# A change to a kernel

A Trainium2 kernel in raw Bass. Each change is traced through the code before it is run; then its result is given, and at the end why.

## The inputs

From the reference program:

~~~python
D_MODEL = 2048
BATCH = 1
SEQ = 512
DEPTH = 2
DEC_BATCH = 8
DEC_SEQ = 4
PAST_LEN = 2048
PAGE_SIZE = 128
N_META = 16
N_A_LAYERS = DEPTH // 2
N_B_LAYERS = DEPTH - N_A_LAYERS
GLA_HEADS = 4
GLA_KEY_DIM = D_MODEL // 2
GLA_VAL_DIM = D_MODEL
GLA_DK = GLA_KEY_DIM // GLA_HEADS
GLA_DV = GLA_VAL_DIM // GLA_HEADS
GATE_RANK = 16
GATE_LOGIT_NORM = 16.0
GLA_CHUNK = 64
GLA_IN_WIDTH = 2 * GLA_KEY_DIM + 2 * GLA_VAL_DIM + GATE_RANK
HEAD_DIM = 64
N_Q_HEADS = D_MODEL // HEAD_DIM
N_KV_HEADS = 8
GROUP = N_Q_HEADS // N_KV_HEADS
Q_WIDTH = N_Q_HEADS * HEAD_DIM
KV_WIDTH = N_KV_HEADS * HEAD_DIM
WINDOW = 128
BLOCK = 128
RMS_EPS = 1e-6
NEG_INF = -1e30
kernel_name = 'yoco_gla_swa_sink_step'
_drawn_inputs = setup_inputs
def setup_inputs(seed: int = 0) -> dict:
    key = jax.random.key(seed)
    ks = jax.random.split(key, 20)
    def nrm(k, shape, scale):
        return jax.random.normal(k, shape, jnp.float32) * scale
    win = min(WINDOW, PAST_LEN)
    return {
        'x_prompt': nrm(ks[0], (BATCH, SEQ, D_MODEL), 1.0),
        'x_sample': nrm(ks[1], (DEC_BATCH, DEC_SEQ, D_MODEL), 1.0),
        'state_gla': nrm(ks[2], (N_A_LAYERS, DEC_BATCH, GLA_HEADS, GLA_DK, GLA_DV), 1.0),
        'cache_k_win': nrm(ks[3], (DEC_BATCH, win, N_KV_HEADS, HEAD_DIM), 1.0),
        'cache_v_win': nrm(ks[4], (DEC_BATCH, win, N_KV_HEADS, HEAD_DIM), 1.0),
        'meta_tokens': nrm(ks[5], (N_META, D_MODEL), 1.0),
        'norm_a': 1.0 + nrm(ks[6], (N_A_LAYERS, D_MODEL), 0.02),
        'w_in_a': nrm(ks[7], (N_A_LAYERS, D_MODEL, GLA_IN_WIDTH), D_MODEL ** -0.5),
        'w_gk2_a': nrm(ks[8], (N_A_LAYERS, GATE_RANK, GLA_KEY_DIM), GATE_RANK ** -0.5),
        'b_gk2_a': nrm(ks[9], (N_A_LAYERS, GLA_KEY_DIM), 0.02),
        'onorm_a': 1.0 + nrm(ks[10], (N_A_LAYERS, GLA_DV), 0.02),
        'w_out_a': nrm(ks[11], (N_A_LAYERS, GLA_VAL_DIM, D_MODEL), GLA_VAL_DIM ** -0.5),
        'norm_kv': 1.0 + nrm(ks[12], (D_MODEL,), 0.02),
        'w_kv': nrm(ks[13], (D_MODEL, 2 * KV_WIDTH), D_MODEL ** -0.5),
        'norm_b': 1.0 + nrm(ks[14], (N_B_LAYERS, D_MODEL), 0.02),
        'w_in_b': nrm(ks[15], (N_B_LAYERS, D_MODEL, 2 * Q_WIDTH), D_MODEL ** -0.5),
        'sinks_b': nrm(ks[16], (N_B_LAYERS, N_Q_HEADS), 1.0),
        'w_out_b': nrm(ks[17], (N_B_LAYERS, Q_WIDTH, D_MODEL), Q_WIDTH ** -0.5),
        'norm_f': 1.0 + nrm(ks[18], (D_MODEL,), 0.02),
    }
def setup_inputs(seed=0):
    import zlib
    import numpy as np
    out = dict(_drawn_inputs(seed))
    spreads = {}
    factors = {'b_gk2_a': 6.489,
     'onorm_a': 5.239,
     'norm_kv': 2.926,
     'norm_b': 8.0,
     'sinks_b': 64.0,
     'norm_f': 8.055}
    for name, (base, spread) in spreads.items():
        noise = np.random.default_rng([zlib.crc32(name.encode()), seed]).standard_normal(out[name].shape)
        drawn = base * np.exp(spread * noise) if base else spread * noise
        out[name] = jnp.asarray(drawn.astype(out[name].dtype))
    for name, factor in factors.items():
        out[name] = (out[name] * factor).astype(out[name].dtype)
    return out
~~~

## The kernel

This version passes the check below. Parts that the changes do not touch are left out, as marked.

~~~python
import numpy as np
import concourse.bass as bass
from concourse import mybir
from contextlib import ExitStack
FP32 = mybir.dt.float32
FP16 = mybir.dt.float16
I32 = mybir.dt.int32
BF16 = mybir.dt.bfloat16
ALU = mybir.AluOpType
ACT = mybir.ActivationFunctionType
AX = mybir.AxisListType
P = 128
DM = 2048
NK = DM // P
SEQ, META, DB, DT = 512, 16, 8, 4
SMP = DB * DT
EXT = SMP + META
TOK = SEQ + EXT
HALF = TOK // 2
LIVE = SEQ + SMP
HALF_B = LIVE // 2
NT = SEQ // P
NB = NT + 1
HEADS, DK, DV = 4, 256, 512
KT, VT = DK // P, DV // P
RANK = 16
GN = 16.0
KV = 8
NORM_STEPS = 16
AR_WORDS = 22296
GRP = 4
HD = 64
EPS = 1e-6
# ... lines 34 to 50 left out
MAGIC = 0x5F3759DF
HI_EXP = 0x7F800000
X_MAX = 2.0 ** 10
W_MAX = 2.0 ** 15
def first(x):
    return isinstance(x, int) and x == 0
def head_unit_at(h, j):
    k = j - 2
    return U_HEAD * h + j, U_HEAD // 2 * h + j // 2, USES * h + k + 1 + (0 if k < 7 else 1 if k == 7 else 2)
# ... lines 60 to 65 left out
def consts_array():
    parts, where, at = [], {}, 0
# ... lines 68 to 103 left out
class Tally:
    def __init__(self, sem, base=0):
        self.sem, self.base, self.n = sem, base, 0
    def inc(self, ins):
        ins.then_inc(self.sem, 1)
        self.n += 1
    @property
    def value(self):
        return self.base + self.n
    def link(self, eng, ins):
        self.inc(ins)
        eng.wait_ge(self.sem, self.value)
def yoco_kernel(nc, I, OUTS):
    ctx = ExitStack()
    _, where = consts_array()
    with ctx:
        def sb(name, shape, dt=FP32):
            return ctx.enter_context(nc.sbuf_tensor(name, shape, dt))
        def sem(name):
            return ctx.enter_context(nc.semaphore(name))
        def sems(name, n):
            return [sem(f"{name}{k}") for k in range(n)]
        H = sb("H", [P, NK, TOK])
        O = sb("O", [P, NK, TOK])
        W = sb("W", [P, WR, NK, P])
        CST = sb("CST", [P, max(b for _, b in where.values())])
        ones = sb("ones", [P, P])
        RB = sb("RB", [P, TOK])
        GV = sb("GV", [P, 76])
        SK = sb("SK", [P, 4 * KV])
        SKR = sb("SKR", [P, KV])
        small = sb("small", [P, 72])
        wjunk = sb("wjunk", [P, DM], mybir.dt.bfloat16)[:]
# ... lines 137 to 139 left out
        undo = sb("undo", [P, 3, 4])
        GS = sb("GS", [P, 3])
        OS = sb("OS", [P, KV])
        out_fix = sb("out_fix", [P, 4])
        step = sb("step", [P, 3, 3])
# ... lines 145 to 147 left out
        ident = C("ident")
        G_A, G_KV, G_B, G_F, B_GK, G_O = 0, 16, 32, 48, 64, 72
        AR = sb("AR", [P, AR_WORDS])
        top = [0]
        def take(shape):
            n = int(np.prod(shape))
            v = AR[:, top[0]:top[0] + n]
            top[0] += n
            assert top[0] <= AR_WORDS, top
            if len(shape) == 2:
                v = v.rearrange("p (a b) -> p a b", a=shape[0])
            if len(shape) == 3:
                v = v.rearrange("p (a b c) -> p a b c", a=shape[0], b=shape[1])
            return v
# ... lines 162 to 168 stand in the diff
        sx = take([P])
        top[0] = 0
        Dd = take([2, KT * TOK])
        Dd = [Dd[:, n, :].rearrange("p (a b) -> p a b", a=KT) for n in range(2)]
        Tt = take([2, KT * TOK])
        Tt = [Tt[:, n, :].rearrange("p (a b) -> p a b", a=KT) for n in range(2)]
# ... lines 175 to 182 left out
        TH = take([2, TOK])
        att, attx = take([NT, P]), take([EXT])
        S = take([KT, DV])
# ... lines 186 to 191 stand in the diff
        glr = take([TOK])
        gk2 = take([DK])
        el = take([KT, NT + DB + 1])
# ... lines 195 to 202 left out
        to = take([4, TOK])
# ... lines 204 to 217 left out
        PP = [ctx.enter_context(nc.psum_tensor(f"PP{n}", [P, 2, 512], FP32)) for n in range(2)]
        BS = ctx.enter_context(nc.psum_tensor("BS", [P, 2, 512], FP32))
        B0, B1 = BS[:, 0, :], BS[:, 1, :]
        B2, B3 = [ctx.enter_context(nc.psum_tensor(f"B{n}", [P, 512], FP32)) for n in (2, 3)]
# ... lines 222 to 238 stand in the diff
        g_act, decay_exp = sem("g_act"), sem("decay_exp")
        d_ready, e_ready, t_ready = sem("d_ready"), sem("e_ready"), sem("t_ready")
        scores_done, scores_kept, attx_ready = sem("scores_done"), sem("scores_kept"), sem("attx_ready")
# ... lines 242 to 267 left out
        COLS = [slice(t * P, (t + 1) * P) for t in range(NT)] + [slice(SEQ, TOK)]
# ... lines 269 to 273 left out
        def PV(k, half=HALF):
# ... lines 275 to 277 left out
        def bank4(b, w=P):
            return b[:, 0:4 * w].rearrange("p (a n) -> p a n", a=4)
# ... lines 280 to 285 left out
        def over(ap, n, axis=1):
            shape = list(ap.shape)
# ... lines 288 to 292 left out
        def parts(buf, n):
            v = buf[:, n, :].bitcast(FP16)
            return v[:, 0:TOK], v[:, TOK:2 * TOK]
# ... lines 296 to 301 left out
        def alone(eng):
            eng.sem_inc(passed, 1)
        ss_c, ms_c, lg_c, rs_c, nt_c = (small[:, 40 + 5 * k:45 + 5 * k] for k in range(5))
        eps_c = small[:, 65:66]
# ... lines 306 to 325 stand in the diff
                elif not (isinstance(u, int) and u < 2):
# ... lines 327 to 338 stand in the diff
            w_out_a = I["w_out_a"][0].rearrange("(k p) n -> p k n", p=P)
            for n in range(NK):
                if n < 2:
                    sp.wait_ge(w_ready, 2 * (U_KV - 2 + n) + 2)
                elif n < 4:
                    sp.wait_ge(proj_done, NK + OUT_A - 3 + n)
                else:
                    sp.wait_ge(proj_done, NK + OUT_A + n - 3)
                sp.dma_start(W[:, n % WR, 0:K_A, :], w_out_a[:, 0:K_A, n * P:(n + 1) * P]).then_inc(w_in[n % WR], 16)
            for j in range(WR):
                sp.wait_ge(proj_done, NK + OUT_A + 12 + j + 1)
# ... lines 350 to 363 left out
        def _(pe):
            mm = nc.tensor.matmul
            def transpose(out, in_):
# ... lines 367 to 389 stand in the diff
                    pe.wait_ge(pp_free[j % 2], freed)
# ... lines 391 to 420 stand in the diff
                for k in range(*ks):
                    if k % (NK // 2) == 0:
                        pe.wait_ge(w_ready, 2 * u + 1 + 2 * k // NK)
                    if k == 0:
                        pe.wait_ge(pp_free[j % 2], 8 + half + use // 2)
# ... lines 426 to 428 left out
                    if fresh is not None:
                        pe.wait_ge(h_ready, fresh + k + 1)
# ... lines 431 to 541 left out
            def ext_base(i):
                pe.wait_ge(o_kept, 5 * i + 4)
                for v in range(VT):
                    last = mm(B0[:, v * EXT:(v + 1) * EXT], Vx[0:EXT, v * P:(v + 1) * P], attx[0:EXT, :],
                              start=(v == 0), stop=False, skip_group_check=True)
# ... lines 547 to 552 stand in the diff
                    pe.wait_ge(smp_new, 2 * DB * i + 2 * GRP)
                for j in range(GRP):
# ... lines 555 to 569 left out
            def seq_state(i, u):
# ... lines 571 to 576 left out
                for a, bank in enumerate((B2, B3)):
                    rows = slice(SMP * a, SMP * (a + 1))
                    last = mm(bank[:], kdm[rows, p, kt * P:(kt + 1) * P], Vs[rows, :], start=True, stop=True)
                last.then_inc(smp_u, 1)
            def out_early(a, b):
                for f in range(a, b):
# ... lines 583 to 591 left out
                    if k == K_A - 1:
                        last.then_inc(proj_done, 1)
            def head_step(i, h, more):
                rec, proj = i is not None, h is not None
                def piece(n, parts):
                    a, b = n * (NK // parts), (n + 1) * (NK // parts)
                    if proj:
                        head_unit(h, a // NK, (a % NK, (b - 1) % NK + 1), more)
                    else:
# ... lines 601 to 606 stand in the diff
                    elif rec:
                        kd_rows(i)
# ... lines 609 to 751 left out
            def group_step(i, g):
                att_, proj = i is not None, g is not None
# ... lines 754 to 802 left out
            for t in range(NT + 1):
                n = LIVE_WID[t]
                last = mm(B0[0:n, 2 * t:2 * t + 2], acc[:, LIVE_COLS[t]], ones[:, 0:2], start=True, stop=True)
            last.then_inc(ms_done, 1)
        @block.scalar
# ... lines 808 to 826 stand in the diff
                    act.wait_ge(block_summed, at[0] - 1)
                alone(act)
                x = W[:, j % 2].rearrange("p k n -> p (k n)")
                A(wjunk, x, ACT.Square, accum_out=WSUM[:, j % 2:j % 2 + 1]).then_inc(w_summed, 1)
            def unit_high(at, j):
                act.wait_ge(w_step, 6 * at[0] + 4)
                if not first(at[0]) and not (isinstance(at[0], int) and at[0] == 1):
                    act.wait_ge(proj_done, NK + at[2])
                for c in range(2):
                    ks = slice(c * NK // 2, (c + 1) * NK // 2)
                    A(w_parts(j % 2)[0][:, ks], W[:, j % 2, ks], ACT.Copy, scale=SCL[:, j % 4, 0:1]).then_inc(w_hi, 1)
            def prepare(at_fn, base, j, last=False):
                unit_high(at_fn(*base, j), j)
                if not last:
                    unit_sum(at_fn(*base, j + 1), j + 1)
            def prepare_high(at_fn, base, j):
                unit_high(at_fn(*base, j), j)
# ... lines 844 to 870 stand in the diff
                if after is not None:
                    act.wait_ge(*after)
                A(halves(o[:, 0:2 * cols]), PV(j, cols), ACT.Copy, scale=unscale(j))
                A(halves(th[:, j % 2, 0:2 * cols]), PV(j, cols), ACT.Tanh, scale=unscale(j, 2)).then_inc(pp_free[j % 2], 1)
# ... lines 875 to 938 left out
            def head_step(i, h, more):
                rec, proj = i is not None, h is not None
# ... lines 941 to 943 left out
                for n in range(8):
# ... lines 945 to 948 left out
                    if rec:
# ... lines 950 to 952 left out
                            end_decay(i)
                        elif n == 7:
# ... lines 955 to 962 stand in the diff
                    if proj and t % 2:
                        prepare_sum(head_unit_at, (h,), 6 + t // 2)
# ... lines 965 to 982 left out
                if proj:
                    prepare(head_unit_at, (h,), 11, last=not more)
                    q_tile(h, 0)
                    if more:
# ... lines 987 to 992 stand in the diff
            head_step(HEADS - 1, None, False)
            def squares(half, base):
                with act.Fori(0, NK // 4) as i:
                    for j in range(4):
                        act.wait_ge(pp_free[j % 2], 8 + half + 2 * i + j // 2 + 1)
                        if j >= 2:
                            act.wait_ge(acc_done, base + 4 * i + j - 1)
                        A(sqa[:, j % 2, :], tile(H, 4 * i + j), ACT.Square).then_inc(sq_a, 1)
                    act.wait_ge(acc_done, base + 4 * i + 4)
# ... lines 1002 to 1063 left out
            def group_step(i, g):
                att_, proj = i is not None, g is not None
# ... lines 1066 to 1083 left out
                if att_:
# ... lines 1085 to 1087 left out
                    A(wjunk[:, 0:2 * LIVE].rearrange("p (a n) -> p a n", a=2), o, ACT.Square,
                      accum_out=OS[:, ds(i, 1)]).then_inc(o_summed, 1)
# ... lines 1090 to 1096 left out
            def out_tiles(i, more=True):
                for j in range(4):
# ... lines 1099 to 1105 left out
                    A(xg[:, j % 2, 0:LIVE], x2[:, j % 2, 0:LIVE], ACT.Copy,
                      scale=GV[:, ds(G_F + 4 * i + j, 1)]).then_inc(xg_ready, 1)
# ... lines 1108 to 1115 left out
            for t in (1, 3):
                act.wait_ge(n_dve, 7)
                A(YR[:, t, :], YR[:, t, :], ACT.Copy, scale=rs_c[:, t:t + 1]).then_inc(y_scaled, 1)
        @block.vector
        def _(dve):
            V = nc.vector
            TT, TS, STT = V.tensor_tensor, V.tensor_scalar, V.scalar_tensor_tensor
            V.memset(ones[:], 1.0)
            V.memset(eps_c, EPS)
            V.memset(small[:, 40:65], 1.0).then_inc(setup, 1)
            dve.wait_ge(setup, 1)
            def newton(y, x, tmp, tally):
                tally.link(dve, TT(tmp, y, y, ALU.mult))
# ... lines 1129 to 1146 stand in the diff
                tally.link(dve, TS(half.bitcast(I32), x.bitcast(I32), 1, None, ALU.logical_shift_right))
                tally.link(dve, TS(guess.bitcast(I32), half.bitcast(I32), -1, MAGIC, ALU.mult, ALU.add))
                tally.link(dve, TS(out.bitcast(I32), guess.bitcast(I32), HI_EXP, None, ALU.bitwise_and))
# ... lines 1150 to 1155 stand in the diff
            scale_of(GS[:], B3[:, 64:67], step[:, 0, :], step[:, 1, :], step[:, 2, :], X_MAX, gt)
            gt.link(dve, V.reciprocal(undo[:, :, 0], GS[:]))
            for k, f in ((1, 1.0), (2, 0.5), (3, 1 / 16)):
                gt.link(dve, TS(undo[:, :, k], undo[:, :, 0], f, None, ALU.mult))
# ... lines 1160 to 1169 stand in the diff
                dve.wait_ge(block_summed, u + 1)
                t = Tally(w_step, 6 * u)
                x, half, guess = (step[:, k, 0:1] for k in range(3))
                scale_of(SCL[:, j % 4, 0:1], total, x, half, guess, W_MAX, t)
                t.link(dve, V.reciprocal(x, SCL[:, j % 4, 0:1]))
                t.link(dve, TS(SCL[:, j % 4, 1:4], undo[:, norm, 1:4], x, None, ALU.mult))
            def unit_low(at, j, halves_=(0, 1)):
                for c in halves_:
                    ks = slice(c * NK // 2, (c + 1) * NK // 2)
                    high, low = w_parts(j % 2)
                    dve.wait_ge(w_hi, 2 * at[0] + c + 1)
                    STT(out=low[:, ks], in0=W[:, j % 2, ks], scalar=SCL[:, j % 4, 0:1], in1=high[:, ks], op0=ALU.mult,
                        op1=ALU.subtract).then_inc(w_ready, 1)
# ... lines 1183 to 1208 stand in the diff
                    op1=ALU.mult).then_inc(gate_done, 1)
            def head_gate(h, j):
                gate(tile(O, VT * h + j), TH, j, (pp_free[j % 2], 8 + 7 * h + j // 2 + 1))
            def head_v_keep(h, j):
                dve.wait_ge(vmain_done, 4 * h + j + 1)
                V.tensor_copy(Vn[:, :, j * P:(j + 1) * P], bank4(B1)).then_inc(vmain_kept, 1)
            def head_v_ext(h, j, after):
# ... lines 1216 to 1219 left out
                V.tensor_copy(Vx[0:EXT, j * P:(j + 1) * P], B1[0:EXT, 0:P]).then_inc(vn_kept, 1)
# ... lines 1221 to 1353 left out
            def head_step(i, h, more):
                rec, proj = i is not None, h is not None
                def prepare(j, part):
                    if part == 0:
                        unit_scale(head_unit_at(h, j), j, 0)
                    unit_low(head_unit_at(h, j), j, (part,))
# ... lines 1360 to 1370 left out
                for n in range(8):
                    if rec:
# ... lines 1373 to 1381 left out
                            end_qk(i)
                        elif n == 6:
                            take_scores(i, 7)
# ... lines 1385 to 1392 stand in the diff
                for t in range(NT):
                    if rec:
# ... lines 1395 to 1462 left out
            for j in range(8):
# ... lines 1464 to 1469 left out
                if j < 4:
# ... lines 1471 to 1473 left out
                    TS(halves(kdup[HD:P, 2 * j + 1, :]), PV(j)[HD:P], un, None, ALU.mult).then_inc(pp_free[j % 2], 1)
                elif j > 4:
                    v_keep(4 * HEADS, j - 5, Wn, Wx)
            dve.wait_ge(h_ready, 3 * NK)
# ... lines 1478 to 1484 stand in the diff
                    src = qB[a:a + HD, r // 2, SEQ:SEQ + SMP].rearrange("p (s t) -> p s t", t=DT)
                    V.tensor_copy(diag_view(Qz, DT * r, DT)[0:HD], src).then_inc(qz_ready, 1)
# ... lines 1487 to 1555 left out
            def group_step(i, g):
                att_, proj = i is not None, g is not None
# ... lines 1558 to 1569 left out
                for n in range(8):
# ... lines 1571 to 1578 left out
                    if proj:
                        at = group_unit_at(g, n // 2 + 1)
# ... lines 1581 to 1599 left out
            x, half, guess = (step[:, k, 0:1] for k in range(3))
# ... lines 1601 to 1635 left out
            for t in (0, 2, 4):
                n = LIVE_WID[t]
                TS(YR[0:n, t, :], YR[0:n, t, :], rs_c[0:n, t:t + 1], None, ALU.mult).then_inc(y_scaled_v, 1)
        @block.gpsimd
# ... lines 1640 to 1645 stand in the diff
                src = I["state_gla"][0, s].rearrange("h (k p) v -> h p k v", p=P)
                src = src[h] if isinstance(h, int) else src[ds(h, 1)].rearrange("h p k v -> (h p) k v")
                alone(pool)
                G.dma_start(S0[:, s % SR, :, :], src).then_inc(s0_in[s % SR], 16)
            def store_state(h, s):
                dst = OUTS[3][0, s].rearrange("h (k p) v -> h p k v", p=P)
# ... lines 1652 to 1665 stand in the diff
                                ALU.mult).then_inc(kdm_ready, 1)
            def head_step(i, more):
                if more:
                    pool.wait_ge(proj_done, NK + USES * i + 10)
                    alone(pool)
                    G.dma_start(gk2[0:RANK, :], gk[:, ds(DK * (i + 1), DK)]).then_inc(gk2_in, 16)
                pool.wait_ge(vn_kept, 4 * i + 4)
                for a in range(2):
                    alone(pool)
                    G.dma_start(Vs[SMP * a:SMP * (a + 1), :], Vx[0:SMP, :]).then_inc(vs_in, 16)
# ... lines 1676 to 1712 left out
            def residual(base, src, dst, half, cols):
# ... lines 1714 to 1717 left out
                def body(i, more):
                    for j in range(4):
                        n = 4 * i + j
                        pool.wait_ge(pp_free[j % 2], 8 + half + 2 * i + j // 2 + 1)
                        if more and src is not None:
                            s_ = src[ds(n + 4, 1)].rearrange("a p n -> (a p) n")
# ... lines 1724 to 1734 left out
                        G.tensor_tensor(acc[:, 0:cols], acc[:, 0:cols], sqa[:, j % 2, 0:cols], ALU.add).then_inc(acc_done, 1)
                    pool.wait_ge(acc_done, base + 4 * i + 4)
# ... lines 1737 to 1740 left out
            pool.wait_ge(rb_ready, 2)
            G.memset(acc[:], 0.0).then_inc(acc_zero, 1)
            pool.wait_ge(acc_zero, 2)
            w = OUTS[6], OUTS[7]
            for c_, name in enumerate(("cache_k_win", "cache_v_win")):
# ... lines 1746 to 1752 stand in the diff
                alone(pool)
                G.dma_start(w[1][s, P - DT:P].rearrange("t k d -> t (k d)"),
                            Wx[DT * s:DT * (s + 1), :]).then_inc(win_out, 16)
            pool.wait_ge(kw_kept, 2)
            G.dma_start(OUTS[4][0].rearrange("w k d -> w (k d)"), kwin).then_inc(win_out, 16)
# ... lines 1758 to 1816 left out
def kernel(**inputs):
# ... lines 1818 to 1821 left out
    for name in _INS:
        a = np.ascontiguousarray(inputs[name])
        arrays[f"in_{name}"] = a
        ins[name] = nc.dram_tensor(f"in_{name}", a.shape, mybir.dt.from_np(a.dtype), kind="ExternalInput").ap()
    table, _ = consts_array()
    arrays["in_consts"] = table
    ins["consts"] = nc.dram_tensor("in_consts", table.shape, FP32, kind="ExternalInput").ap()
# ... lines 1829 to 1832 left out
~~~

## The check

Each version is built for the chip and then run in the instruction-level simulator with its race detector on. The run must end, and the outputs must be finite and agree with the reference within bounds. A version can fail by a data race, a semaphore race, a deadlock, NaN or inf, wrong values, a read of memory that it has not written, or a refusal by the build. The simulator fills memory that was never written with NaN and refuses most reads of bytes that still belong to an earlier tile.

## Change 1, to the kernel above

~~~diff
--- before.py
+++ after.py
@@ -162,7 +162,6 @@
         XR = take([5, DM])
         junk = take([DM])
         tn = junk[:, 0:3 * TOK].rearrange("p (a b) -> p a b", a=3)
-        xt = take([2, TOK])
         NV = take([P])
         nv_sq = take([3 * NK])
         diag = take([5, P])
@@ -186,6 +185,9 @@
         S0 = take([SR, KT, DV])
         o_sb = take([2, VT * P])
         wglr = o_sb[:, 0, 0:NK * RANK].rearrange("p (a b) -> p a b", a=NK)
+        lr_sel = o_sb[:, 0, NK * RANK:NK * RANK + RANK]
+        lr_parts = o_sb[:, 1, 0:2 * NK * RANK].bitcast(FP16).rearrange("p (s a b) -> p s a b", s=2, a=NK)
+        lr_sum = Tt[0].rearrange("p k n -> p (k n)")[:, 0:TOK]
         sq = take([VT * P])
         rr, ra, rv = take([P]), take([P]), take([P])
         kdR = take([DK])
@@ -222,17 +224,20 @@
         x0T = nc.dram_tensor("x0T", (NK, P, TOK), FP32, kind="Internal").ap()
         x1T = nc.dram_tensor("x1T", (NK, P, TOK), FP32, kind="Internal").ap()
         cst_in, x_in, vec_in = sem("cst_in"), sems("x_in", 5), sem("vec_in")
+        id_in, xe_done, xe_kept = sem("id_in"), sem("xe_done"), sem("xe_kept")
+        lr_summed, lr_kept = sem("lr_summed"), sem("lr_kept")
         w_in, w_staged = sems("w_in", WR), sems("w_staged", 2)
         w_summed, block_summed, w_step = sem("w_summed"), sem("block_summed"), sem("w_step")
         w_hi, w_ready = sem("w_hi"), sem("w_ready")
         o_summed, os_ready, os_done, os_step = sem("o_summed"), sem("os_ready"), sem("os_done"), sem("os_step")
         gs_ready, gs_done, gs_step = sem("gs_ready"), sem("gs_done"), sem("gs_step")
+        t_even, t_odd = sem("t_even"), sem("t_odd")
         t_ready_x, x_hi, glr_step, gate_done = sem("t_ready_x"), sem("x_hi"), sem("glr_step"), sem("gate_done")
         wglr_in, gk2_in = sem("wglr_in"), sem("gk2_in")
         proj_done, pp_free = sem("proj_done"), sems("pp_free", 2)
         setup, sink_rows, passed, stage_step = sem("setup"), sem("sink_rows"), sem("passed"), sem("stage_step")
         vecs_done, vecs_kept = sem("vecs_done"), sem("vecs_kept")
-        row_ss, rs_act, rs_dve = sem("row_ss"), sem("rs_act"), sem("rs_dve")
+        row_ss, rs_dve = sem("row_ss"), sem("rs_dve")
         diag_ready, bc_done, rb_ready = sem("diag_ready"), sem("bc_done"), sem("rb_ready")
         h_ready, x0_out, glr_kept = sem("h_ready"), sems("x0_out", 2), sem("glr_kept")
         th_ready, vtr_done, vn_kept = sem("th_ready"), sem("vtr_done"), sem("vn_kept")
@@ -306,20 +311,12 @@
         block = ctx.enter_context(nc.Block())
         @block.sync
         def _(sp):
-            sp.dma_start(CST[:], I["consts"]).then_inc(cst_in, 16)
+            sp.dma_start(CST[:, 0:P], I["consts"][:, 0:P]).then_inc(id_in, 16)
+            sp.dma_start(XR[0:SMP, NT, :], I["x_sample"].rearrange("b t d -> (b t) d")).then_inc(x_in[NT], 16)
+            sp.dma_start(XR[SMP:EXT, NT, :], I["meta_tokens"]).then_inc(x_in[NT], 16)
             for t in range(NT):
                 sp.dma_start(XR[:, t, :], I["x_prompt"][0, t * P:(t + 1) * P, :]).then_inc(x_in[t], 16)
-            sp.dma_start(XR[0:SMP, NT, :], I["x_sample"].rearrange("b t d -> (b t) d")).then_inc(x_in[NT], 16)
-            sp.dma_start(XR[SMP:EXT, NT, :], I["meta_tokens"]).then_inc(x_in[NT], 16)
-            rows = ((G_A, "norm_a", NK), (G_B, "norm_b", NK), (B_GK, "b_gk2_a", KT * HEADS), (G_O, "onorm_a", VT))
-            for at, name, n in rows:
-                sp.dma_start(NV[at:at + n, :], I[name].rearrange("a (n p) -> (a n) p", p=P)).then_inc(vec_in, 16)
-            for at, name in ((G_KV, "norm_kv"), (G_F, "norm_f")):
-                sp.dma_start(NV[at:at + NK, :], I[name].rearrange("(n p) -> n p", p=P)).then_inc(vec_in, 16)
-            sp.dma_start(small[0:1, 0:32], I["sinks_b"]).then_inc(vec_in, 16)
-            sp.dma_start(small[0:KV, 32:36], I["sinks_b"].rearrange("a (g r) -> (a g) r", r=GRP)).then_inc(vec_in, 16)
             w_in_a = I["w_in_a"][0].rearrange("(k p) n -> p k n", p=P)
-            sp.dma_start(wglr, w_in_a[:, :, 6144:6144 + RANK]).then_inc(wglr_in, 16)
             def weights(u, j, src, col, whole=None):
                 if whole is not None:
                     sp.wait_ge(proj_done, NK + whole)
@@ -327,12 +324,18 @@
                     sp.wait_ge(w_ready, 2 * u - 2)
                 alone(sp)
                 sp.dma_start(W[:, j % 2, :, :], src[:, :, ds(col, P)]).then_inc(w_staged[j % 2], 16)
+            def tables():
+                rest = I["consts"].shape[1]
+                sp.dma_start(CST[:, P:rest], I["consts"][:, P:rest]).then_inc(cst_in, 16)
+                sp.dma_start(wglr, w_in_a[:, :, 6144:6144 + RANK]).then_inc(wglr_in, 16)
             def head_weights(h):
                 kinds = [4096 + h * DV, 4096 + h * DV + P, 4096 + h * DV + 2 * P, 4096 + h * DV + 3 * P,
                          2048 + h * DV, 2048 + h * DV + P, 2048 + h * DV + 2 * P, 2048 + h * DV + 3 * P,
                          1024 + h * DK, 1024 + h * DK + P, h * DK, h * DK + P]
                 for j, col in enumerate(kinds):
                     weights(head_unit_at(h, j)[0], j, w_in_a, col)
+                    if first(h) and j == 1:
+                        tables()
             head_weights(0)
             with sp.Fori(1, HEADS) as h:
                 head_weights(h)
@@ -367,23 +370,20 @@
                 k = in_.shape[0]
                 b = in_.start_partition() if callable(in_.start_partition) else in_.start_partition
                 return nc.tensor.transpose(out, in_, CST[b:b + k, b:b + k])
-            pe.wait_ge(cst_in, 16)
-            pe.wait_ge(vec_in, 128)
-            pe.wait_ge(setup, 1)
-            transpose(B2[:, 0:76], NV[0:76, :])
-            mm(B3[:, 0:32], ones[0:1, :], small[0:1, 0:32], start=True, stop=True)
-            pe.wait_ge(sink_rows, 1)
-            mm(B3[:, 32:40], sx[0:KV, :], ident[0:KV, 0:KV], start=True, stop=True).then_inc(vecs_done, 1)
-            def x_tile(n):
-                if n >= 2:
-                    pe.wait_ge(pp_free[n % 2], n // 2)
-                for t in range(NT):
-                    if n == 0:
-                        pe.wait_ge(x_in[t], 16)
-                    transpose(PP[n % 2][:, 0, COLS[t]], XR[:, t, n * P:(n + 1) * P])
-                if n == 0:
-                    pe.wait_ge(x_in[NT], 32)
-                transpose(PP[n % 2][:, 1, 0:EXT], XR[0:EXT, NT, n * P:(n + 1) * P]).then_inc(proj_done, 0 + 1)
+            pe.wait_ge(id_in, 16)
+            pe.wait_ge(x_in[NT], 32)
+            for n in range(NK):
+                last = transpose(BS[:, n // 8, (n % 8) * EXT:(n % 8 + 1) * EXT], XR[0:EXT, NT, n * P:(n + 1) * P])
+                if n % 8 == 7:
+                    last.then_inc(xe_done, 1)
+            def x_rows(t):
+                pe.wait_ge(x_in[t], 16)
+                for b in range(4):
+                    if t:
+                        pe.wait_ge(pp_free[b // 2], 2 * (t - 1) + 2 if t == NT - 1 else 2 * (t - 1) + b % 2 + 1)
+                    for n in range(4 * b, 4 * b + 4):
+                        last = transpose(PP[b // 2][:, b % 2, (n % 4) * P:(n % 4 + 1) * P], XR[:, t, n * P:(n + 1) * P])
+                    last.then_inc(proj_done, 1)
             def block_sum(u, j, out, freed=None):
                 pe.wait_ge(w_summed, u + 1)
                 if freed is not None:
@@ -391,30 +391,45 @@
                 alone(pe)
                 top_half = WSUM[:].bitcast(BF16)[:, 2 * (j % 2) + 1:2 * (j % 2) + 2]
                 mm(out, ones[:].bitcast(BF16)[:, 1:2 * P:2], top_half, start=True, stop=True).then_inc(block_summed, 1)
-            def low_rank(k):
-                pe.wait_ge(t_ready_x, k + 1)
-                for c, b in enumerate((B2, B3)):
-                    last = mm(b[0:RANK, 0:HALF], wglr[:, k, :], tn[:, k % 3, c * HALF:(c + 1) * HALF], start=(k == 0),
-                              stop=(k == NK - 1))
-                last.then_inc(glr_step, 1)
+            x_rows(0)
+            pe.wait_ge(vec_in, 128)
+            pe.wait_ge(setup, 1)
+            transpose(B2[:, 0:76], NV[0:76, :])
+            mm(B3[:, 0:32], ones[0:1, :], small[0:1, 0:32], start=True, stop=True)
+            x_rows(1)
+            pe.wait_ge(sink_rows, 1)
+            mm(B3[:, 32:40], sx[0:KV, :], ident[0:KV, 0:KV], start=True, stop=True).then_inc(vecs_done, 1)
+            x_rows(2)
             pe.wait_ge(vecs_kept, 2)
             pe.wait_ge(gs_ready, 2)
             mm(B3[:, 64:67], ones[:], GS[:], start=True, stop=True).then_inc(gs_done, 1)
-            x_tile(0)
-            x_tile(1)
+            x_rows(3)
+            block_sum(0, 0, B2[:, 0:1])
+            pe.wait_ge(xe_kept, 2)
             pe.wait_ge(diag_ready, 5)
             for t in range(NT):
                 mm(B0[:, COLS[t]], ones[:], diag[:, t, :], start=True, stop=True)
             mm(B1[:, 0:EXT], ones[0:EXT, :], diag[0:EXT, NT, 0:EXT], start=True, stop=True).then_inc(bc_done, 1)
-            pe.wait_ge(wglr_in, 16)
-            for n in range(2, NK):
-                x_tile(n)
-                low_rank(n - 2)
-                if n == 6:
-                    pe.wait_ge(rb_ready, 1)
-                    block_sum(0, 0, B0[:, 0:1])
-            low_rank(NK - 2)
-            low_rank(NK - 1)
+            def low_rank_total():
+                pe.wait_ge(lr_summed, 1)
+                pe.wait_ge(rb_ready, 1)
+                mm(B0[:, 0:1], ones[:], OS[:, 0:1], start=True, stop=True).then_inc(gs_done, 1)
+            def low_rank():
+                pe.wait_ge(gs_ready, 3)
+                wide = 2 * RANK
+                for r in range(NK // 4):
+                    for w, s_, x_, e in ((0, r == 0, 0, False), (0, False, 1, False), (1, False, 0, r == NK // 4 - 1)):
+                        for c, b in enumerate((B2, B3)):
+                            for q in range(4):
+                                k = 4 * r + q
+                                last = mm(b[wide * q:wide * (q + 1), 0:HALF], lr_parts[:, w, k, :],
+                                          parts(H, k)[x_][:, c * HALF:(c + 1) * HALF], start=s_, stop=e)
+                last.then_inc(glr_step, 1)
+            def low_rank_join():
+                pe.wait_ge(lr_kept, 3)
+                for c, b in enumerate((B0, B1)):
+                    last = mm(b[0:RANK, 0:HALF], lr_sel, lr_sum[:, c * HALF:(c + 1) * HALF], start=True, stop=True)
+                last.then_inc(glr_step, 1)
             def project(at, j, use, half, src, fresh=None, ks=(0, NK), after=None, cols=HALF):
                 u = at[0]
                 w_high, w_low = w_parts(j % 2)
@@ -547,6 +562,7 @@
                 last.then_inc(extbase, 1)
             def seq_read(i, g):
                 if g == 0:
+                    pe.wait_ge(cst_in, 16)
                     pe.wait_ge(qs_ready, i + 1)
                     pe.wait_ge(s_ready, 10 * i + 10)
                 else:
@@ -601,6 +617,8 @@
                         out_early(a, b)
                 for n in range(8):
                     piece(n, 2)
+                    if first(h) and n in (1, 5, 7):
+                        (low_rank_total, low_rank, low_rank_join)[n // 3]()
                     if rec and n < 7:
                         scores(i, n)
                         n == 6 and scores(i, 7)
@@ -808,19 +826,19 @@
         def _(act):
             A = nc.scalar.activation
             act.wait_ge(setup, 1)
-            for t in range(NT + 1):
+            for s, t in enumerate((NT, 0, 1, 2, 3)):
                 n = WID[t]
                 act.wait_ge(x_in[t], 16 if t < NT else 32)
-                if t:
-                    act.wait_ge(row_ss, t)
+                if s:
+                    act.wait_ge(row_ss, s)
                 A(junk[0:n, :], XR[0:n, t, :], ACT.Square, accum_out=ss_c[0:n, t:t + 1]).then_inc(row_ss, 1)
-            act.wait_ge(rs_dve, 1)
-            A(lg_c, ms_c, ACT.Ln).then_inc(rs_act, 1)
-            act.wait_ge(rs_act, 1)
-            A(rs_c, lg_c, ACT.Exp, scale=-0.5).then_inc(rs_act, 1)
-            act.wait_ge(vecs_done, 1)
-            A(SK[:], B3[:, 0:32], ACT.Copy, scale=-1.0).then_inc(vecs_kept, 1)
-            A(SKR[:], B3[:, 32:40], ACT.Copy, scale=-1.0).then_inc(vecs_kept, 1)
+                if s == 3:
+                    act.wait_ge(vecs_done, 1)
+                    A(SK[:], B3[:, 0:32], ACT.Copy, scale=-1.0).then_inc(vecs_kept, 1)
+                    A(SKR[:], B3[:, 32:40], ACT.Copy, scale=-1.0).then_inc(vecs_kept, 1)
+            for b in (2, 3):
+                act.wait_ge(proj_done, 4 * NT - 3 + b)
+                nc.scalar.copy(O[:, 4 * b:4 * b + 4, COLS[3]], bank4(PP[1][:, b % 2, :])).then_inc(pp_free[1], 1)
             def unit_sum(at, j):
                 act.wait_ge(w_staged[j % 2], 16 * (at[1] + 1))
                 if not (isinstance(at[0], int) and at[0] < 2):
@@ -844,27 +862,36 @@
             def prepare_sum(at_fn, base, j):
                 unit_sum(at_fn(*base, j), j)
             def x_high(buf, src, n, base, cols=TOK):
-                act.wait_ge(t_ready_x, base + n + 1)
+                act.wait_ge(t_ready_x, base - NK + n + 1)
                 A(parts(buf, n)[0][:, 0:cols], src, ACT.Copy).then_inc(x_hi, 1)
-            for n in range(NK + 1):
-                if n < NK:
-                    act.wait_ge(proj_done, n + 1)
-                    if n >= 2:
-                        act.wait_ge(t_ready_x, n - 1)
-                        act.wait_ge(x0_out[n % 2], 16 * (n // 2))
-                    nc.scalar.copy(xt[:, n % 2, 0:SEQ], PP[n % 2][:, 0, :])
-                    nc.scalar.copy(xt[:, n % 2, SEQ:TOK], PP[n % 2][:, 1, 0:EXT]).then_inc(pp_free[n % 2], 1)
-                if n:
-                    x_high(H, tn[:, (n - 1) % 3, :], n - 1, 0)
-                if n == 4:
-                    unit_sum(head_unit_at(0, 0), 0)
-                if n == 8:
-                    prepare(head_unit_at, (0,), 0)
-            act.wait_ge(glr_step, NK)
-            for b in range(2):
-                act.wait_ge(x0_out[b], 8 * NK)
-            A(glr[0:RANK, 0:HALF], B2[0:RANK, 0:HALF], ACT.Copy, scale=undo[0:RANK, 0, 1:2]).then_inc(g_act, 1)
-            A(glr[0:RANK, HALF:TOK], B3[0:RANK, 0:HALF], ACT.Copy, scale=undo[0:RANK, 0, 1:2]).then_inc(glr_kept, 1)
+            unit_sum(head_unit_at(0, 0), 0)
+            act.wait_ge(bc_done, 1)
+            nc.scalar.copy(RB[:, 0:SEQ], B0[:])
+            nc.scalar.copy(RB[:, SEQ:TOK], B1[:, 0:EXT]).then_inc(rb_ready, 1)
+            unit_high(head_unit_at(0, 0), 0)
+            for n in range(NK):
+                act.wait_ge((t_even, t_odd)[n % 2], n // 2 + 1)
+                A(parts(H, n)[0], tn[:, n % 3, :], ACT.Copy, scale=GV[:, G_A + n:G_A + n + 1]).then_inc(x_hi, 1)
+                if n == 1:
+                    unit_sum(head_unit_at(0, 1), 1)
+                if n == 10:
+                    unit_high(head_unit_at(0, 1), 1)
+            act.wait_ge(wglr_in, 16)
+            act.wait_ge(w_summed, 2)
+            A(wjunk[:, 0:NK * RANK].rearrange("p (a b) -> p a b", a=NK), wglr, ACT.Square, accum_out=OS[:, 0:1]).then_inc(lr_summed, 1)
+            act.wait_ge(lr_summed, 1)
+            act.wait_ge(x0_out[0], 16)
+            def low_rank_high():
+                act.wait_ge(gs_step, 15)
+                A(lr_parts[:, 0, :, 0:RANK], wglr, ACT.Copy, scale=out_fix[:, 0:1]).then_inc(lr_kept, 1)
+            def low_rank_keep():
+                act.wait_ge(glr_step, 1)
+                for c, b in enumerate((B2, B3)):
+                    nc.scalar.copy(lr_sum[:, c * HALF:(c + 1) * HALF], b[:, 0:HALF]).then_inc(lr_kept, 1)
+            def low_rank_out():
+                act.wait_ge(glr_step, 2)
+                A(glr[0:RANK, 0:HALF], B0[0:RANK, 0:HALF], ACT.Copy, scale=out_fix[0:RANK, 1:2]).then_inc(g_act, 1)
+                A(glr[0:RANK, HALF:TOK], B1[0:RANK, 0:HALF], ACT.Copy, scale=out_fix[0:RANK, 1:2]).then_inc(glr_kept, 1)
             G0 = 1
             def gate(o, th, j, done, after=None, cols=HALF):
                 act.wait_ge(proj_done, NK + done)
@@ -955,8 +982,10 @@
                             kd_keep(i)
                     if proj and n == 7:
                         prepare_sum(head_unit_at, (h,), 5)
-                    if proj and n % 2 == 0:
+                    if proj and n % 2 == 0 and not (first(h) and n == 0):
                         prepare_high(head_unit_at, (h,), n // 2 + 1)
+                    if first(h) and n in (2, 5, 7):
+                        (low_rank_high, low_rank_keep, low_rank_out)[n // 3]()
                     if proj and n in (3, 5, 7):
                         head_gate(h, n // 2)
                 for t in range(NT):
@@ -987,6 +1016,7 @@
                         prepare(head_unit_at, (h,), 12)
                     q_tile(h, 1)
             head_step(None, 0, True)
+            act.wait_ge(x0_out[1], 48)
             with act.Fori(0, HEADS - 2) as i:
                 head_step(i, i + 1, True)
             head_step(HEADS - 2, HEADS - 1, False)
@@ -1129,18 +1159,20 @@
                 tally.link(dve, TT(tmp, tmp, x, ALU.mult))
                 tally.link(dve, TS(tmp, tmp, -0.5, 1.5, ALU.mult, ALU.add))
                 tally.link(dve, TT(y, y, tmp, ALU.mult))
+            for b in range(2):
+                dve.wait_ge(xe_done, b + 1)
+                V.tensor_copy(O[:, 8 * b:8 * b + 8, SEQ:TOK], BS[:, b, 0:8 * EXT].rearrange("p (n e) -> p n e", n=8)).then_inc(xe_kept, 1)
+            def x_rows(t, banks=(0, 1, 2, 3)):
+                for b in banks:
+                    dve.wait_ge(proj_done, 4 * t + b + 1)
+                    V.tensor_copy(O[:, 4 * b:4 * b + 4, COLS[t]], bank4(PP[b // 2][:, b % 2, :])).then_inc(pp_free[b // 2], 1)
+            x_rows(0)
             dve.wait_ge(vec_in, 128)
             V.tensor_copy(sx[0:KV, :].rearrange("p (s r t) -> p s r t", r=GRP, t=DT),
                           small[0:KV, 32:36].unsqueeze(1).unsqueeze(3).broadcast_to([KV, DB, GRP, DT])).then_inc(sink_rows, 1)
-            dve.wait_ge(row_ss, NT + 1)
+            x_rows(1)
+            dve.wait_ge(vecs_done, 1)
             c = Tally(rs_dve)
-            c.link(dve, TS(ms_c, ss_c, 1.0 / DM, EPS, ALU.mult, ALU.add))
-            dve.wait_ge(rs_act, 2)
-            newton(rs_c, ms_c, nt_c, c)
-            dve.wait_ge(cst_in, 16)
-            for t in range(NT + 1):
-                TS(diag[:, t, :], ident, rs_c[:, t:t + 1], None, ALU.mult).then_inc(diag_ready, 1)
-            dve.wait_ge(vecs_done, 1)
             c.link(dve, V.tensor_copy(GV[:], B2[:, 0:76]))
             def scale_of(out, total, x, half, guess, factor, tally):
                 tally.link(dve, TS(x, total, factor ** -2, 1e-36, ALU.mult, ALU.max))
@@ -1150,6 +1182,7 @@
             gt = Tally(gs_ready)
             gt.link(dve, TT(nv_sq, GV[:, 0:3 * NK], GV[:, 0:3 * NK], ALU.mult))
             gt.link(dve, V.tensor_reduce(GS[:], nv_sq.rearrange("p (a n) -> p a n", a=3), AX.X, ALU.add))
+            x_rows(2)
             dve.wait_ge(vecs_kept, 2)
             dve.wait_ge(gs_done, 1)
             gt = Tally(gs_step)
@@ -1160,10 +1193,16 @@
             gt.link(dve, TT(GV[:, 0:3 * NK].rearrange("p (a n) -> p a n", a=3), GV[:, 0:3 * NK].rearrange(
                 "p (a n) -> p a n", a=3), GS[:].unsqueeze(2).broadcast_to([P, 3, NK]), ALU.mult))
             c.link(dve, TS(GV[:, G_O:G_O + VT], GV[:, G_O:G_O + VT], 0.5, None, ALU.mult))
-            dve.wait_ge(bc_done, 1)
-            V.tensor_copy(RB[:, 0:SEQ], B0[:])
-            V.tensor_copy(RB[:, SEQ:TOK], B1[:, 0:EXT]).then_inc(rb_ready, 1)
-            dve.wait_ge(rb_ready, 1)
+            x_rows(3, (0, 1))
+            dve.wait_ge(row_ss, NT + 1)
+            c.link(dve, TS(ms_c, ss_c, 1.0 / DM, EPS, ALU.mult, ALU.add))
+            c.link(dve, TS(nt_c.bitcast(I32), ms_c.bitcast(I32), 1, None, ALU.logical_shift_right))
+            c.link(dve, TS(rs_c.bitcast(I32), nt_c.bitcast(I32), -1, MAGIC, ALU.mult, ALU.add))
+            for _ in range(3):
+                newton(rs_c, ms_c, nt_c, c)
+            dve.wait_ge(id_in, 16)
+            for t in range(NT + 1):
+                TS(diag[:, t, :], ident, rs_c[:, t:t + 1], None, ALU.mult).then_inc(diag_ready, 1)
             def unit_scale(at, j, norm, total=None):
                 u = at[0]
                 total = PP[j % 2][:, 1, 300:301] if total is None else total
@@ -1183,26 +1222,49 @@
             def x_low(buf, src, n, base, cols=TOK):
                 dve.wait_ge(x_hi, base + n + 1)
                 TT(parts(buf, n)[1][:, 0:cols], src, parts(buf, n)[0][:, 0:cols], ALU.subtract).then_inc(h_ready, 1)
-            for n in range(NK + 1):
-                if n < NK:
-                    dve.wait_ge(pp_free[n % 2], n // 2 + 1)
-                    if n >= 3:
-                        dve.wait_ge(glr_step, n - 2)
-                        dve.wait_ge(h_ready, n - 2)
-                    STT(out=tn[:, n % 3, :], in0=xt[:, n % 2, :], scalar=GV[:, G_A + n:G_A + n + 1], in1=RB[:],
-                        op0=ALU.mult, op1=ALU.mult).then_inc(t_ready_x, 1)
-                if n:
-                    x_low(H, tn[:, (n - 1) % 3, :], n - 1, 0)
+            unit_scale(head_unit_at(0, 0), 0, 0, B2[:, 0:1])
+            for b in range(2):
+                dve.wait_ge(pp_free[b], 8)
+            dve.wait_ge(rb_ready, 1)
+            def x_tile(n):
+                if n >= 3:
+                    dve.wait_ge(h_ready, n - 2)
+                TT(tn[:, n % 3, :], O[:, n, :], RB[:], ALU.mult).then_inc(t_even, 1)
+            x_tile(0)
+            unit_low(head_unit_at(0, 0), 0, (0,))
+            for n in range(NK):
+                if n + 1 < NK and n % 2:
+                    x_tile(n + 1)
+                dve.wait_ge(x_hi, n + 1)
+                STT(out=parts(H, n)[1], in0=tn[:, n % 3, :], scalar=GV[:, G_A + n:G_A + n + 1], in1=parts(H, n)[0], op0=ALU.mult,
+                    op1=ALU.subtract).then_inc(h_ready, 1)
+                if n == 4:
+                    unit_low(head_unit_at(0, 0), 0, (1,))
                 if n == 8:
-                    unit_scale(head_unit_at(0, 0), 0, 0, B0[:, 0:1])
-                if n == 9:
-                    unit_low(head_unit_at(0, 0), 0)
-            for b in range(2):
-                dve.wait_ge(x0_out[b], 8 * NK)
+                    unit_scale(head_unit_at(0, 1), 1, 0)
+                if n in (13, 15):
+                    unit_low(head_unit_at(0, 1), 1, (n // 2 - 6,))
+            dve.wait_ge(cst_in, 16)
             dve.wait_ge(h_ready, NK)
             V.memset(att[:, :, :].rearrange("p t n -> p (t n)"), 0.0)
             V.memset(attx, 0.0).then_inc(setup, 1)
-            dve.wait_ge(setup, 2)
+            V.memset(lr_parts.rearrange("p s a b -> p (s a b)"), 0.0).then_inc(setup, 1)
+            TT(lr_sel, ident[:, 0:RANK], ident[:, SMP:SMP + RANK], ALU.add).then_inc(setup, 1)
+            dve.wait_ge(setup, 4)
+            for q in range(2, 4):
+                TT(lr_sel, lr_sel, ident[:, SMP * q:SMP * q + RANK], ALU.add).then_inc(setup, 1)
+                dve.wait_ge(setup, 3 + q)
+            def low_rank_scale():
+                dve.wait_ge(gs_done, 2)
+                t = Tally(gs_step, 9)
+                x, half, guess = (step[:, k, 0:1] for k in range(3))
+                scale_of(out_fix[:, 0:1], B0[:, 0:1], x, half, guess, W_MAX, t)
+                t.link(dve, V.reciprocal(x, out_fix[:, 0:1]))
+                t.link(dve, TS(out_fix[:, 1:2], undo[:, 0, 1:2], x, None, ALU.mult))
+            def low_rank_low():
+                dve.wait_ge(lr_kept, 1)
+                STT(out=lr_parts[:, 1, :, 0:RANK], in0=wglr, scalar=out_fix[:, 0:1], in1=lr_parts[:, 0, :, 0:RANK], op0=ALU.mult,
+                    op1=ALU.subtract).then_inc(gs_ready, 1)
             def gate(o, th, j, ready, cols=TOK):
                 dve.wait_ge(*ready)
                 STT(out=o[:, 0:cols], in0=th[:, j % 2, 0:cols], scalar=1.0, in1=o[:, 0:cols], op0=ALU.add,
@@ -1385,8 +1447,10 @@
                             take_ext(i)
                         elif n == 7:
                             meta_state(i)
-                    if proj:
+                    if proj and not (first(h) and n < 2):
                         prepare(n // 2 + 1, n % 2)
+                    if first(h) and n in (2, 4):
+                        (low_rank_scale, low_rank_low)[n // 2 - 1]()
                     if proj and n % 2:
                         head_gate(h, n // 2)
                     early(8 * n, 8 * n + 8)
@@ -1478,7 +1542,7 @@
             V.memset(Wm, 0.0).then_inc(setup, 1)
             V.memset(Qz[0:HD].rearrange("p s n -> p (s n)"), 0.0).then_inc(setup, 1)
             v_keep(4 * HEADS, 3, Wn, Wx)
-            dve.wait_ge(setup, 4)
+            dve.wait_ge(setup, 8)
             def spread_q(i):
                 for r in range(GRP):
                     a = HD * (r % 2)
@@ -1640,6 +1704,13 @@
         def _(pool):
             G = nc.gpsimd
             G.memset(acc[:], 0.0).then_inc(acc_zero, 1)
+            rows = ((G_A, "norm_a", NK), (G_B, "norm_b", NK), (B_GK, "b_gk2_a", KT * HEADS), (G_O, "onorm_a", VT))
+            for at, name, n in rows:
+                G.dma_start(NV[at:at + n, :], I[name].rearrange("a (n p) -> (a n) p", p=P)).then_inc(vec_in, 16)
+            for at, name in ((G_KV, "norm_kv"), (G_F, "norm_f")):
+                G.dma_start(NV[at:at + NK, :], I[name].rearrange("(n p) -> n p", p=P)).then_inc(vec_in, 16)
+            G.dma_start(small[0:1, 0:32], I["sinks_b"]).then_inc(vec_in, 16)
+            G.dma_start(small[0:KV, 32:36], I["sinks_b"].rearrange("a (g r) -> (a g) r", r=GRP)).then_inc(vec_in, 16)
             gk = I["w_gk2_a"][0]
             G.dma_start(gk2[0:RANK, :], gk[:, 0:DK]).then_inc(gk2_in, 16)
             def load_state(h, s):
@@ -1652,14 +1723,23 @@
                 dst = dst[h] if isinstance(h, int) else dst[ds(h, 1)].rearrange("h p k v -> (h p) k v")
                 alone(pool)
                 G.dma_start(dst, S0[:, s % SR, :, :]).then_inc(s0_out[s % SR], 16)
+            for b in range(2):
+                pool.wait_ge(pp_free[b], 8)
+            pool.wait_ge(xe_kept, 2)
+            pool.wait_ge(rb_ready, 1)
+            for n in range(1, NK, 2):
+                if n >= 3:
+                    pool.wait_ge(h_ready, n - 2)
+                G.tensor_tensor(tn[:, n % 3, :], O[:, n, :], RB[:], ALU.mult).then_inc(t_odd, 1)
+                if n % 4 == 3:
+                    m = n // 4
+                    alone(pool)
+                    G.dma_start(x0T[4 * m:4 * m + 4].rearrange("n p t -> p n t"), O[:, 4 * m:4 * m + 4, :]).then_inc(x0_out[m and 1], 16)
             for s in range(SR):
                 load_state(0, s)
-            for n in range(NK):
-                pool.wait_ge(pp_free[n % 2], n // 2 + 1)
-                alone(pool)
-                G.dma_start(x0T[n], xt[:, n % 2, :]).then_inc(x0_out[n % 2], 16)
-            for b in range(2):
-                pool.wait_ge(x0_out[b], 8 * NK)
+            pool.wait_ge(x0_out[0], 16)
+            pool.wait_ge(x0_out[1], 48)
+            pool.wait_ge(cst_in, 16)
             def own_keys(i, p):
                 alone(pool)
                 G.tensor_scalar(kdm[0:2 * SMP, p, :], kdR[0:2 * SMP, :], C("pair_of", 0, 2 * SMP)[:, p:p + 1], None,
@@ -1746,7 +1826,7 @@
                 alone(pool)
                 G.dma_start(w[c_][:, 0:P - DT], I[name][:, DT:P]).then_inc(win_out, 16)
             pool.wait_ge(vn_kept, 4 * HEADS + 4)
-            pool.wait_ge(setup, 3)
+            pool.wait_ge(setup, 7)
             G.dma_start(Wm[P - META:P, :], Wx[SMP:EXT, :]).then_inc(vm_in, 16)
             G.dma_start(OUTS[5][0].rearrange("w k d -> w (k d)"), Wn[:, NT - 1, :]).then_inc(win_out, 16)
             for s in range(DB):
~~~

### Trace

1. The diff in order.
   - `xt` is dropped. `lr_sel`, `lr_parts` and `lr_sum` become views of `o_sb` and `Tt[0]`.
   - New semaphores are `id_in, xe_done, xe_kept, lr_summed, lr_kept, t_even, t_odd`; `rs_act` goes.
   - SP loads ident, the ext rows, then x. Tables and `wglr` follow unit 1.
   - PE: ext transposes into BS, `x_rows` by token block into PP, block sum in B2, low rank in fp16 inside head 0.
   - PE also gains `cst_in` in `seq_read`.
   - ACT: reordered squares, two bank copies, RB copies, high parts scaled by GV, low-rank steps at n=2,5,7.
   - DVE: copies into O, rsqrt by shift plus three Newton steps, even tiles, low parts, `setup` now up to 6, then 8.
   - Pool: vector loads, odd tiles, four x0T stores on `x0_out`.

2. Views. `lr_parts` takes 2*16*16 = 512 words of `o_sb` slot 1, which is 1024 fp16 = 2*16*32, matching s, a and the inferred b=32. `lr_sel` is words 256..271 of slot 0, past `wglr`. The old version already loaded `wglr` and S0 while XR, junk, NV and diag were live, and removing `xt` only shortens that phase. `lr_sum` lies at words 2240..2799 of AR, inside old XR. ACT writes it after `glr_step` 1, long after PE's transposes and its own squares. Disjoint or ordered.

3. PP handshake. `x_rows(t)` raises `proj_done` four times per t, so 16 = NK in all.
   - For t=1, b=2, PE waits `pp_free[1]` for 1; for t=2, b=3, it waits for 4. Both are DVE copies of that same bank.
   - For t=3 it waits for 6, which is every earlier DVE increment.
   - ACT's copies wait `4 * NT - 3 + b`, that is 15 and 16, the counts for banks 2 and 3 of t=3.

   Can ACT and DVE increments on `pp_free[1]` be confused? ACT's come only after PE has seen 6 there. Both semaphores end at 8, which `project` expects.

4. Is the start-up free of a cycle?
   - PE `x_rows(0)`, vector transposes, then `x_rows(1)` need DVE `x_rows(0)`; `sink_rows` follows `vec_in` = 8*16 = 128.
   - ACT waits `vecs_done` only at s=3. PE wants `vecs_kept` 2 and `gs_ready` 2 after `x_rows(2)`, and DVE raises the latter before its own `x_rows(2)`.
   - DVE then needs `gs_done` 1, already issued before PE's `x_rows(3)`.
   - `block_sum(0)` needs ACT's `unit_sum`, which follows ACT's two bank copies. `diag_ready` 5 comes from DVE, then `bc_done`, then ACT's RB.

   No wait points backwards.

5. PSUM in this phase. `block_sum(0, 0, B2)` overwrites the vector bank after `gs_ready` 2, which follows the GV copy. B3 columns 64:67 are written after `vecs_kept` 2. B0/B1 are reused for RB after `xe_kept` 2. The ext transposes fill 8*48 = 384 columns per bank. No bank has two engines unordered.

6. Does DVE read its own ext copies without a wait? `TT(tn..., O[:, n, :], RB[:])` has no `xe_kept` wait. The chain is `xe_kept` 2 to PE, `bc_done`, ACT, `rb_ready` 1, and DVE waits `rb_ready`. Main columns are closed by `pp_free` 8 on both. Pool waits for all three explicitly.

7. tn slots, three deep.
   - DVE makes tiles 0, 2 (at n=1), 4 (at n=3), up to 14 (n=13): eight `t_even`. Pool makes 1..15: eight `t_odd`. ACT waits `n // 2 + 1`.
   - Tile 3 reuses slot 0 after `h_ready` 1; tile 4 reuses slot 1 after 2; tile 15 waits 13, which covers tile 12 in slot 0.
   - `h_ready` follows the low pass, which followed `x_hi`, so both readers are done. tn overlays junk, and `row_ss` 5 precedes diag and thus every tn write.

   GV is complete before `x_tile(0)`, so ACT's scale is ordered by `t_even` 1.

8. Weights in that loop. DVE `unit_low(0,(0,))` gives `w_ready` 1, n=4 gives 2, n=13 and 15 give 3 and 4 (`n // 2 - 6` = 0, 1). At n=8 DVE waits `block_summed` 2. `h_ready` is 9 then, enough for PE's k=0..7 and k=8. The place of PE's second block sum is in omitted lines; formerly DVE asked for it during piece 0's step, matching a sum by the middle of unit 0. ACT's `unit_high` of unit 1 after n=10 waits `w_step` 10, made at DVE n=8.

9. Counts for low rank. `scale_of` links 4; `gs_step` reaches 4+1+3+1 = 9, and `Tally(gs_step, 9)` adds 4+1+1, giving 15 as ACT waits. `gs_done` goes to 2, `gs_ready` to 3, `lr_kept` to 1+2 = 3, `glr_step` to 2.

10. Head 0 order.
    - PE n=1 total: `lr_summed` precedes ACT's head step.
    - DVE n=2: `prepare(2,0)`, whose high parts ACT makes before `low_rank_high`; then scale; ACT gets 15.
    - DVE n=4 low, `gs_ready` 3; PE n=5 low rank; ACT n=5 keep, then gate 2.
    - PE n=7 join waits `lr_kept` 3; unit 3 needs `pp_free[1]` 9, from ACT's n=3 gate. ACT n=7 output follows.

    The index expressions `n // 3` and `n // 2 - 1` select 0,1,2 and 0,1. No cycle in the printed waits.

11. Low-rank arithmetic. Outputs start at partitions 0, 32, 64, 96, each 32 wide: legal column tiles. Could one q's `start` erase another's sum? The Trainium skill's PSUM page says clearing acts per bank and per quadrant written, so they are independent. Each quadrant starts once per bank, at r=0 first pass, and stops at r=3 last pass. The selector adds ident columns 0, 32, 64, 96, summing the four groups; padded rows are memset zero before `setup` 4. The undo is `undo[:,0,1]` over the weight scale, matching the old scale. The norm-based scale bounds weights near 2^15, within fp16.

12. B0/B1 after the join: may PE overwrite B1 with V before ACT reads it? ACT's output copy precedes its gate 3, and DVE's gate 3 waits that gate's `pp_free`. V must then be evacuated by one of them; the exact PE wait is omitted.

13. O and x0T. Stores at n=3,7,11,15 go to `x0_out[0]` once (16) and `x0_out[1]` three times (48), both waited at full totals. ACT waits the first before head 0's gates on tiles 0..3, the second before head 1.

14. `setup`: 1, 2 (att), 3, 4, 5, 6, then Wm 7 and Qz 8. The waits 7 and 8 match. Tables: DVE waits `cst_in` before memsets and Pool before keys. `t_ready_x` loses NK increments, and `x_high` subtracts NK.

15. Rsqrt: about 3% initial error falls below fp32 rounding in three steps. Unused ext rows hold 1.0.

16. No fault is met. The riskiest new access is the quadrant-packed accumulation in B2/B3, closed by per-quadrant `start` and `gs_ready` 3; the rest of the risk is the unseen second block sum. The forecast is that the version passes.

Verdict before the run: it passes the check (chance of passing: 77 in 100).

### Result

The version passed the check. It also gave the right result on a Trainium2 chip.

## Why change 1 passed

A near version failed with a data race:

~~~text
RaceCondition: Single-core race (core 0)
WRITE(O) without proper synchronization with prior op READ(O) that updates x0_out1 to 16, but this WRITE only waited on x0_out1 >= 0. The prior op is SDMA packets on SWDGE queue 0 (qPoolDynamic) engines 0,1,2,3,4,5,6,7,8,9,10,11,12,13,14,15 (#10 on engine 0).
Prior Instruction I-15685 :  PL DMACopy out=[dt.float32@x0T_set+286720:[[560, 128], [71680, 4], [1, 560]]] in=[dt.float32@O_set+2240:[[8960, 128], [560, 4], [1, 560]]] queue=qPoolDynamic mode=Copy oob_is_err=True cce_op=AluOpType.bypass single_packet=False ant_dge_precooked=False  update:S[x0_out1]+=16
[cut]
~~~

From that version to this one:

~~~diff
--- before.py
+++ after.py
@@ -1017,4 +1017,5 @@
                     q_tile(h, 1)
             head_step(None, 0, True)
+            act.wait_ge(x0_out[1], 48)
             with act.Fori(0, HEADS - 2) as i:
                 head_step(i, i + 1, True)
~~~

The new stores read `O` itself: `G.dma_start(x0T[4 * m:4 * m + 4]...)` takes tiles 4m to 4m+3 from `O`, and the gates later reuse those tiles. ACT's gate begins with `A(halves(o[:, 0:2 * cols]), PV(j, cols), ACT.Copy, ...)`, on tile `VT * h + j`.

Head 0 overwrites tiles 0 to 3. The first store reads these and raises `x0_out[0]` to 16, and `act.wait_ge(x0_out[0], 16)` stands before that head. Tiles 4 to 15 leave in three stores on `x0_out[1]`, ending at 48. They are reused from head 1 on, and `act.wait_ge(x0_out[1], 48)` stands directly before the loop that starts head 1. Waiting for the full total matters, since the Trainium skill's DMA page says that only the full increment shows the data has moved.

The near version lacks only that line. Its message names the store at `x0T_set+286720` reading `O_set+2240`. With 71680 elements per `x0T` tile and 560 per `O` tile, both offsets are tile 4, so m = 1 and tiles 4 to 7. The writer "only waited on x0_out1 >= 0". The writing instruction is cut off; it is likely ACT's gate copy of head 1. Pool's own wait for 48 did not order that write.

The rule, that an engine's write must be ordered after the pending DMA's read, comes from the message.

The trace in hindsight. The forecast was right. Step 13 decided it: it counts one store on `x0_out[0]` (16) and three on `x0_out[1]` (48), and places ACT's two waits before the heads that overwrite those tiles. The near version's message confirms that the second wait is needed. Step 16 named the quadrant-packed sums as the riskiest access, while the near version broke on the stores of `O`. Steps 8 and 12 rested on left-out lines, the place of the second block sum and the reuse of `B1`; the passing run settles both for the simulator, and the chip run gave the right result.

To carry over. When a change makes a DMA store read straight from a buffer that is reused later, instead of from a staging copy, map each store to the tiles it reads, and check that the engine which first overwrites them waits for the full total of that store's semaphore, itself or through a signal from an engine that has waited for it.
